# A change to a kernel

A Trainium2 kernel in Tile. Each change is traced through the code before it is run; then its result is given, and at the end why.

## The inputs

From the reference program:

~~~python
D_MODEL = 1024
BATCH = 1
SEQ = 512
DEPTH = 1
GRID_W = 64
CTX_LEN = 256
NA_HEADS = 8
NA_HEAD_DIM = 64
NA_WIDTH = NA_HEADS * NA_HEAD_DIM
NA_KH = 8
NA_KW = 16
NA_QB_W = 16
NA_KB_W = NA_QB_W + NA_KW
NA_NCB = GRID_W // NA_QB_W
HG_HEADS = 4
HG_DK = 128
HG_WIDTH = HG_HEADS * HG_DK
HG_CHUNK = 64
MIX_WIDTH = NA_WIDTH + HG_WIDTH
IN_COLS = 3 * NA_WIDTH + 5 * HG_WIDTH
PEER_HEADS = 8
PEER_NKEYS = 128
PEER_EXPERTS = PEER_NKEYS * PEER_NKEYS
PEER_TOPK = 16
PEER_DQ = 256
PEER_BLOCK = 128
N_MOD = 6
EPS = 1e-6
SB_HEADS = 8
SB_HEAD_DIM = 64
SB_WIDTH = SB_HEADS * SB_HEAD_DIM
MLA_HEADS = 8
MLA_NOPE_DIM = 64
MLA_ROPE_DIM = 32
MLA_V_DIM = 64
MLA_Q_RANK = 384
MLA_KV_RANK = 256
MLA_WIDTH = MLA_HEADS * MLA_V_DIM
MLA_QK_DIM = MLA_NOPE_DIM + MLA_ROPE_DIM
Q_BLOCK = 128
ROPE_BASE = 10000.0
SPLITS = (SB_WIDTH, SB_WIDTH, SB_WIDTH, SB_WIDTH,
          MLA_Q_RANK, MLA_KV_RANK, MLA_ROPE_DIM, MLA_WIDTH,
          D_MODEL, D_MODEL)
IN_WIDTH = int(sum(SPLITS))
def setup_inputs(seed=0):
    out = dict(first_inputs(seed))
    for name, value in second_inputs(seed + 1).items():
        if name != "x":
            out[name + "_2"] = value
    return out
def setup_inputs(seed=0):
    import zlib
    import numpy as np
    out = dict(_drawn_inputs(seed))
    spreads = {}
    factors = {'ctx': 2.833,
     'b_mod': 5.407,
     'norm1': 5.118,
     'norm2': 3.796,
     'na_rpb': 8.0,
     'hg_lb': 5.201,
     'hg_norm': 6.613,
     'b_ada_2': 8.0,
     'norm_gain_2': 8.0,
     'q_norm_gain_2': 8.0,
     'w_uq_2': 6.682,
     'kv_norm_gain_2': 8.0,
     'w_ukv_2': 3.224,
     'w_branch_b_2': 3.332,
     'final_norm_gain_2': 2.773}
    for name, (base, spread) in spreads.items():
        noise = np.random.default_rng([zlib.crc32(name.encode()), seed]).standard_normal(out[name].shape)
        drawn = base * np.exp(spread * noise) if base else spread * noise
        out[name] = jnp.asarray(drawn.astype(out[name].dtype))
    for name, factor in factors.items():
        out[name] = (out[name] * factor).astype(out[name].dtype)
    return out
~~~

## The kernel

This version passes the check below. Parts that the changes do not touch are left out, as marked.

~~~python
import math
from contextlib import ExitStack
import numpy as np
import concourse.bass as bass
import concourse.tile as tile
from concourse import mybir
from concourse.masks import make_identity
F32 = mybir.dt.float32
I32 = mybir.dt.int32
U32 = mybir.dt.uint32
AF = mybir.ActivationFunctionType
OP = mybir.AluOpType
AX = mybir.AxisListType
PSUM = bass.MemoryType.PSUM
P = 128
T = 512
L = 256
TC = T + L
D = 1024
KT = D // P
NB = T // P
EPS = 1e-6
NEG = -1e30
GW = 256
NA_W = ((0, 2), (0, 3), (1, 3), (2, 2))
def _cols(w, width=GW):
    k, n = w.shape
    return w.reshape(k // P, P, n // width, width).transpose(2, 1, 0, 3).reshape(n // width, P, (k // P) * width)
def _pcol(v):
    v = v.reshape(-1, v.shape[-1])
    return v.reshape(v.shape[0], -1, P).transpose(2, 0, 1).reshape(P, -1)
def _na_index():
    idx = []
# ... lines 34 to 38 left out
        r2 = np.arange(8)[None, :, None]
# ... lines 40 to 52 left out
def layout(i):
# ... lines 54 to 93 left out
    rope[64:, 0] = np.tile(inv, 4)
    rope[64:, 1] = np.tile(np.concatenate([-np.ones(16), np.ones(16)]), 2)
# ... lines 96 to 104 left out
    f["smask"] = np.concatenate([t >= s, t < s], axis=1).astype(np.float32)
    return {k: np.ascontiguousarray(v) for k, v in f.items()}
F32R = mybir.dt.float32r
DRAM = bass.MemoryType.DRAM
BF16 = mybir.dt.bfloat16
NDENSE = 3
NS = 6
NSP = 88
PRE = 52
GEN = 3
GR = 1
G0 = 4
G1 = G0 + GR * 4 * NDENSE
BORDER = (3, 0, 1, 2)
NLIST = 8
HOLD = (34, 44, 51)
LAST = 4
MOD_ORDER = (0, 5, 1, 6, 2, 7, 3, 4)
EARLY = 3
NAB = 3
def program(tc, a, out, tap=None):
    nc = tc.nc
    V, S, G, PE, DMA = nc.vector, nc.scalar, nc.gpsimd, nc.tensor, nc.sync
    top = ExitStack()
    def pool(es, name, bufs=1, space=None, side=None):
        kw = dict(name=name, bufs=bufs)
        if space is not None:
            kw["space"] = space
        if side is not None:
            kw["side"] = side
        if space is not DRAM:
            kw["reuse_waits"] = "tile"
        return es.enter_context(tc.tile_pool(**kw))
    def raw(t, off, dims):
        return bass.AP(tensor=t.tensor, offset=t.offset + off, ap=[t.ap[0]] + [list(d) for d in dims])
    def dbg(name, t):
        if tap is not None and name in tap:
            DMA.dma_start(tap[name], t)
# ... lines 143 to 145 left out
    ident = cp.tile([P, P], F32, name="ident")
    make_identity(nc, ident)
    ones = cp.tile([P, 2], F32, name="ones")
    V.memset(ones, 1.0)
    mhalf = cp.tile([P, 1], F32, name="mhalf")
    V.memset(mhalf, -0.5)
    vecs = cp.tile([P, 125], F32, name="vecs")
    n1T, ng2T, bmT, baT, qgT, kgT, lbT, n2T, nfT = (
        vecs[:, x:y] for x, y in ((0, 8), (8, 16), (16, 64), (64, 88), (88, 91), (91, 93), (93, 109), (109, 117), (117, 125)))
    cs = cp.tile([P, KT, 3], F32, name="cs")
# ... lines 156 to 158 left out
    def mm(ps, lhs, rhs, first=True, last=True):
        last_mm[0] = PE.matmul(ps, lhs, rhs, start=first, stop=last)
    class Split:
        def __init__(self, hi, lo):
            self.hi, self.lo = hi, lo
    class Chunks:
        def __init__(self, n):
            self.t = [None] * n
        def __getitem__(self, ix):
            return self.t[ix[1]][:, ix[2]]
    def split(src, hi, lo, ehi=None, elo=None):
        (ehi or S.copy)(hi, src)
        (elo or V.tensor_tensor)(lo, src, hi.bitcast(F32), op=OP.subtract)
    def wload(name, j, k=KT):
        his, los = [], []
        for k0 in range(0, k, 4):
            n = min(4, k - k0)
            r = wpool["w"].tile([P, 4, GW], F32, name="wr")[:, :n, :]
            DMA.dma_start(r.rearrange("p k n -> p (k n)"), a[name][j][:, k0 * GW:(k0 + n) * GW])
            hi = wpool["w"].tile([P, 4, GW], F32R, name="wh")[:, :n, :]
            lo = wpool["w"].tile([P, 4, GW], F32R, name="wl")[:, :n, :]
            split(r, hi, lo)
            his += [hi[:, i, :] for i in range(n)]
            los += [lo[:, i, :] for i in range(n)]
        return Split(his, los)
    def proj_T(ps, w, m0, m, x, n0, n, k=KT):
        ms, ns = slice(m0, m0 + m), slice(n0, n0 + n)
        for kt in range(k):
            mm(ps[:m, :n], w.hi[kt][:, ms], x.hi[:, kt, ns], kt == 0, False)
            mm(ps[:m, :n], w.hi[kt][:, ms], x.lo[:, kt, ns], False, False)
            mm(ps[:m, :n], w.lo[kt][:, ms], x.hi[:, kt, ns], False, kt == k - 1)
    def proj_N(ps, x, t0, w, n=GW, k=KT):
        ts = slice(t0, t0 + P)
        for kt in range(k):
            mm(ps[:, :n], x.hi[:, kt, ts], w.hi[kt][:, :n], kt == 0, False)
            mm(ps[:, :n], x.hi[:, kt, ts], w.lo[kt][:, :n], False, False)
            mm(ps[:, :n], x.lo[:, kt, ts], w.hi[kt][:, :n], False, kt == k - 1)
    def rsqrt_mean(dst, ss, n):
        w = ss.shape[-1]
        V.tensor_scalar(dst, ss, 1.0 / n, EPS, op0=OP.mult, op1=OP.add)
        G.tensor_tensor(dst, dst, mhalf.to_broadcast([P, w]), op=OP.pow)
    def rstd_of(src, scr):
        ss = sm.tile([P, 1], F32, name="ss")
        S.activation(scr, src, AF.Square, accum_out=ss)
        r = sm.tile([P, 1], F32, name="rstd")
        rsqrt_mean(r, ss, D)
        return r
    cvec = cp.tile([P, 3 * KT + 32], F32, name="cvec")
# ... lines 207 to 211 left out
    pick = cp.tile([P, 32], F32, name="pick")
    V.reduce_sum(pick, ident.rearrange("p (g c) -> p c g", g=4), axis=AX.X)
    modT = cp.tile([P, 9, KT], F32, name="modT")
    def gemv_rows(ps, w, k0):
        for i in range(4):
            mm(ps[32 * i:32 * i + 32, :], cvec[:, 3 * (k0 + i):3 * (k0 + i) + 32], w[:, i, :], k0 == 0, k0 == 4)
    def gemv_T(pl, ps_pool, wname, part, v, slot, bias, tag="pm", share=False):
        for h2 in range(2):
            ps = ps_pool.tile([P, 512], F32, name=tag)
            for h in range(2):
                hf = 2 * h2 + h
                for k0 in (0, 4):
                    w = wpool["w"].tile([P, 4, GW], F32, name="wr") if share else pl.tile([P, 4, GW], F32, name="wg", bufs=2)
                    DMA.dma_start(w.rearrange("p k n -> p (k n)"), a[wname][4 * part + hf][:, k0 * GW:(k0 + 4) * GW])
                    gemv_rows(ps[:, h * GW:(h + 1) * GW], w, k0)
            row = pl.tile([P, 512], F32, name="row", bufs=1)
            S.copy(row, ps)
            ps = ps_pool.tile([P, 512], F32, name=tag)[:, :KT].rearrange("p (k o) -> p k o", o=2)
# ... lines 230 to 232 left out
    def bcast(ps_pool, dst, colT):
        for hf in range(2):
            ps = ps_pool.tile([P, 512], F32, name="pm")
            for k in range(4):
                mm(ps[:, k * P:(k + 1) * P], colT[:, 4 * hf + k:4 * hf + k + 1].to_broadcast([P, P]), ident)
            S.copy(dst[:, hf * 512:(hf + 1) * 512], ps)
    def to_hT(srcs, x, off, A_, B_, tp, stg):
        n = len(srcs) * P
        for kt in range(KT):
            ps = tp.tile([P, 512], F32, name="tp")
            for j, s_ in enumerate(srcs):
                PE.transpose(ps[:, j * P:(j + 1) * P], s_[:, kt * P:(kt + 1) * P], ident)
            t = stg.tile([P, 512], F32, name="hf", bufs=2)
            S.activation(t[:, :n], ps[:, :n], AF.Identity, bias=B_[:, kt:kt + 1], scale=A_[:, kt:kt + 1])
            split(t[:, :n], x.hi[:, kt, off:off + n], x.lo[:, kt, off:off + n], V.tensor_copy, V.tensor_tensor)
    eY = ExitStack()
    yp = pool(eY, "yT", side="right")
    yT = yp.tile([P, KT, T], F32, name="yT")
    class Turns:
        def __init__(self, *pools):
            self.pools, self.n = pools, 0
        def tile(self, *args, **kw):
            self.n += 1
            return self.pools[self.n % len(self.pools)].tile(*args, **kw)
# ... lines 257 to 263 left out
    hT = Split(hp.tile([P, KT, TC], F32R, name="hTh"), hp.tile([P, KT, TC], F32R, name="hTl"))
    with ExitStack() as es:
        st = pool(es, "stage", 2)
        pg = pool(es, "pg", 1, PSUM)
        xs = []
        mrow = st.tile([P, 2 * D], F32, name="mrow", bufs=1)
        for i, j in enumerate(MOD_ORDER):
            if 1 <= i <= NB:
                t = st.tile([P, D], F32, name="xin", bufs=4)
                DMA.dma_start(t, a["x"][(i - 1) * P:i * P, :])
                xs.append(t)
            ps = pg.tile([P, 512], F32, name=f"pg{i % 2}")
            for k0 in (0, 4):
                w = st.tile([P, 4, GW], F32, name="wm", bufs=6)
# ... lines 278 to 280 left out
        for b in range(2):
            t = st.tile([P, D], F32, name="cin", bufs=2)
            DMA.dma_start(t, a["ctx"][b * P:(b + 1) * P, :])
            xs.append(t)
        pt = pg.tile([P, 2 * KT, 2], F32, name="pt")
        for j in range(2 * KT):
            mm(pt[:, j, :], mrow[:, j * P:(j + 1) * P], pick[:, 0:2])
        mx = [cp.tile([P, 2 * KT], F32, name=f"mx{v}") for v in range(2)]
# ... lines 289 to 291 left out
        for t in xs:
            scr = st.tile([P, D], F32, name="scr", bufs=2)
# ... lines 294 to 297 left out
    cosT = cp.tile([P, T], F32, name="cosT")
    with ExitStack() as eh:
        st = pool(eh, "ropes", 1)
        po32 = st.tile([P, T], I32, name="po32")
        DMA.dma_start(po32[64:P], a["pos"].to_broadcast([64, T]))
        rp = st.tile([P, 2], F32, name="rp")
        DMA.dma_start(rp, a["rope"])
        ang = st.tile([P, T], F32, name="ang")
# ... lines 306 to 309 left out
        PIB = 3.1415925
        for lo_, hi_, sh in ((96, P, 0.0), (64, 96, 0.25)):
            nf = st.tile([P, T], F32, name="nf")[lo_:hi_]
            ni = st.tile([P, T], I32, name="ni")[lo_:hi_]
# ... lines 314 to 329 left out
    kT = kvp.tile([P, 4, TC], F32, name="kT")
    vp = kvp.tile([P, 6, 512], F32, name="vp")
    lb0 = cp.tile([P, 8], F32, name="lb0")
    lb1 = cp.tile([P, 8], F32, name="lb1")
    z0, z1 = lbT[:, 0:8], lbT[:, 8:16]
    lm = sm.tile([P, 8], F32, name="lbm")
# ... lines 336 to 344 left out
    with ExitStack() as es:
        gp = pool(es, "gla")
        g2 = pool(es, "gla2", 2)
        lev = gp.tile([P, 7, P], I32, name="lev")
# ... lines 349 to 351 left out
        for p in range(2):
            Fs = [g2.tile([P, 2, TC], F32, name="F") for _ in range(2)]
            for d in range(2):
                w = wload("w_in", 8 + 2 * d + p)
                for h in range(2):
                    F_ = Fs[h]
                    for n0, n in ((0, T), (T, L)):
                        ps = pm.tile([P, 512], F32, name="pm")
# ... lines 360 to 365 left out
            for h in range(2):
                ps = pm.tile([P, 512], F32, name="pm")
                proj_T(ps, w, h * P, P, hT, 0, T)
                Qr = g2.tile([P, T], F32, name="Qr")
# ... lines 370 to 372 left out
            vn = gp.tile([P, 6, GW], F32, name="vn")
            w = wload("w_in", 12 + p)
            for t in range(6):
                ps = pm.tile([P, 512], F32, name="pm")
                proj_N(ps, hT, t * P, w)
                S.copy(vn[:, t, :], ps[:, :GW])
            hgnB = gp.tile([P, GW], F32, name="hgnB")
            DMA.dma_start(hgnB, a["hgn"][:, p * GW:(p + 1) * GW].to_broadcast([P, GW]))
            gs = gp.tile([P, NB, GW], F32, name="gs")
            w = wload("w_in", 14 + p)
            for t in range(NB):
                ps = pm.tile([P, 512], F32, name="pm")
# ... lines 385 to 388 left out
            for h in range(2):
                F_, Qr = Fs[h], Qrs[h]
                vh = vn[:, :, h * P:(h + 1) * P]
                K_ = g2.tile([P, 2, TC], F32, name="K")
                Q_ = g2.tile([P, 2, T], F32, name="Q")
# ... lines 394 to 396 left out
                A_ = g2.tile([P, NB, P], F32, name="A")
                K0 = g2.tile([P, T], F32, name="Kx")
                V.tensor_add(K0, K_[:, 0, :T], K_[:, 1, :T])
                ps = pA.tile([P, NB, P], F32, name="pA")
# ... lines 401 to 405 left out
                for k in range(7):
                    h_ = 1 << k
                    b2 = 2 * h_
                    Kx = g2.tile([P, T], F32, name="Kx")
# ... lines 410 to 413 left out
                    ps = pA.tile([P, NB, P], F32, name="pA")
# ... lines 415 to 423 left out
                    tn = gp.tile([P, 2, nt // 2], F32, name=f"tot{k}")
# ... lines 425 to 429 left out
                St = gp.tile([P, 2, NB, P], F32, name="St")
                for d in range(2):
                    chunks = [4, 5] + ([0, 1, 2] if d == 0 else [3, 2, 1])
                    kn = g2.tile([P, 5, P], F32, name="kn")
                    ps = pA.tile([P, NB, P], F32, name="pA")
                    ps2 = pA.tile([P, NB, P], F32, name="pA")
# ... lines 436 to 439 left out
                    ps = pA.tile([P, NB, P], F32, name="pA")
# ... lines 441 to 449 left out
                ss = sm.tile([P, NB], F32, name="hss")
                rs = sm.tile([P, NB], F32, name="hrs")
                scr = gp.tile([P, P], F32, name="hscr")
                po = pO.tile([P, NB, P], F32, name="pO")
# ... lines 454 to 461 left out
                yn = gp.tile([P, NB, P], F32, name="yn")
                for c in range(NB):
                    V.scalar_tensor_tensor(yn[:, c, :], po[:, c, :], rs[:, c:c + 1], gs[:, c, h * P:(h + 1) * P], op0=OP.mult, op1=OP.mult)
                ps = tp.tile([P, 512], F32, name="tp")
# ... lines 466 to 468 left out
    def vproj(j):
        w = wload("w_in", 4 + j)
        cs_ = slice(j * GW, (j + 1) * GW)
        for t in range(6):
            ps = pm.tile([P, 512], F32, name="pm")
# ... lines 474 to 477 left out
            vt = kvp.tile([P, GW], F32, name="vt", bufs=2)
# ... lines 479 to 483 left out
    def kproj(j):
        w = wload("w_in", 2 + j)
        for m in range(2):
            ps = pm.tile([P, 512], F32, name="pm")
            proj_T(ps, w, m * P, P, hT, 0, T)
            S.copy(kT[:, 2 * j + m, :T].rearrange("p (b r c) -> p b r c", r=8, c=16), ps.rearrange("p (r b c) -> p b r c", b=4, c=16))
            ps = pm.tile([P, 512], F32, name="pm")
            proj_T(ps, w, m * P, P, hT, T, L)
            S.copy(kT[:, 2 * j + m, T:], ps[:, :L])
# ... lines 493 to 496 left out
    with ExitStack() as es:
# ... lines 498 to 500 left out
        qT = np_.tile([P, 4, T], F32, name="qT")
        def qproj(j):
            w = wload("w_in", j)
            for m in range(2):
                ps = pm.tile([P, 512], F32, name="pm")
                proj_T(ps, w, m * P, P, hT, 0, T)
                S.mul(qT[:, 2 * j + m, :].rearrange("p (b r c) -> p b r c", r=8, c=16), ps.rearrange("p (r b c) -> p b r c", b=4, c=16), 0.125)
# ... lines 508 to 513 left out
        HH = [slice(0, 64), slice(64, P)]
        for hp2 in range(4):
            pv = pV.tile([P, 4, P], F32, name="pv")
            sums = n2.tile([P, 8], F32, name="sums")
            bts = []
            for hh in range(2):
                bt = n2.tile([P, 2304], F32, name="nab", bufs=NAB)
                DMA.dma_start(bt, a["nab"][2 * hp2 + hh])
                bts.append(bt)
            for qb in (0, 1, 3, 2):
# ... lines 524 to 527 left out
                pss = [pS.tile([P, 1024], F32, name="pS") for _ in range(2)]
# ... lines 529 to 532 left out
                for hh in range(2):
                    sc = n2.tile([P, 640], F32, name="sc", bufs=4)
                    mx_ = sm.tile([P, 1], F32, name="mx")
# ... lines 536 to 538 left out
                    pT = n2.tile([P, 5, P], F32, name="pT", bufs=4)
                    gw = 4 if nk == 2 else 3
                    for g0 in range(0, nk + 2, gw):
                        m = min(gw, nk + 2 - g0)
                        pt = tp.tile([P, 512], F32, name="tp")
# ... lines 544 to 554 left out
            rs_ = pm.tile([P, 512], F32, name="pm")
# ... lines 556 to 558 left out
            rn = n2.tile([P, T], F32, name="rn")
# ... lines 560 to 564 left out
            if hp2 < 3:
                part = 2 + hp2
                gemv_T(gv, pm, "w_mod", part, 0, part, bmT[:, part * 8:part * 8 + 8])
        V.scalar_tensor_tensor(modT[:, 4, :], modT[:, 4, :], 1.0, n2T, op0=OP.add, op1=OP.mult)
    dbg("yT", yT)
    eH.close()
    ND = NDENSE
    nd = ND * P
    dpx = pool(top, "dramx", 1, DRAM)
    x1d = dpx.tile([NB, P, D], F32, name="x1d")
# ... lines 575 to 577 left out
    h2T = Split(hq.tile([P, KT, T], F32R, name="h2h"), hq.tile([P, KT, T], F32R, name="h2l"))
    eM = ExitStack()
    dp = pool(eM, "dram", 1, DRAM)
    gd = dp.tile([32, P, ND * 4, P], F32, name="gd")
    sd = dp.tile([NSP, P, ND * P], F32, name="sd")
    mp = pool(eM, "mid")
    gt2T = modT[:, 5, :]
    h2g = {b: mp.tile([P, D], F32, name=f"h2_{b}") for b in range(ND, NB)}
    idx = {b: mp.tile([P, P], I32, name=f"idx{b}") for b in range(ND, NB)}
    gate = {b: mp.tile([P, P], F32, name=f"gate{b}") for b in range(ND, NB)}
    selT = [mp.tile([P, 3, P], F32, name=f"selT{b}") for b in range(ND)]
    ior = mp.tile([P, P], F32, name="ior")
    def h2_of(b, x):
        t = h2g[b] if b in h2g else st.tile([P, D], F32, name="h2t")
        r = rstd_of(x, t)
        V.scalar_tensor_tensor(t, x, r, A2, op0=OP.mult, op1=OP.mult)
        V.tensor_add(t, t, B2)
        c0 = b * P
        for g in range(2):
            ps = tp.tile([P, 512], F32, name="tp").rearrange("p (k c) -> p k c", k=4)
            for k in range(4):
                kt = 4 * g + k
                PE.transpose(ps[:, k, :], t[:, kt * P:(kt + 1) * P], ident)
            hi, lo = (x_[:, 4 * g:4 * g + 4, c0:c0 + P] for x_ in (h2T.hi, h2T.lo))
            S.copy(hi, ps)
            V.tensor_tensor(lo, ps, hi.bitcast(F32), op=OP.subtract)
    sbuf = pool(eM, "sbufS", NS)
    pS = pool(eM, "pS3", 2, PSUM)
    with ExitStack() as es:
        st = pool(es, "stage2", 2)
        tp = pool(es, "tp2a", 2, PSUM)
        pm = pool(es, "pm2a", 3, PSUM)
        A2 = st.tile([P, D], F32, name="A2", bufs=1)
        B2 = st.tile([P, D], F32, name="B2", bufs=1)
        yS = Split(st.tile([P, KT, T], F32R, name="yh", bufs=1), st.tile([P, KT, T], F32R, name="yl", bufs=1))
        gt1 = st.tile([P, D], F32, name="gt1", bufs=1)
        bcast(pm, gt1, modT[:, 2, :])
        xt = [st.tile([P, D], F32, name=f"x{b}", bufs=1) for b in range(NB)]
# ... lines 616 to 619 left out
        for j in range(4):
# ... lines 621 to 625 left out
            for b in range(NB):
                ps = pm.tile([P, 512], F32, name="pm")
                proj_N(ps, yS, b * P, w)
                t = st.tile([P, GW], F32, name="t1")
# ... lines 630 to 636 left out
    def s_part(e, elo=None):
        u_ = wpool["w"].tile([P, KT, P], F32, name="wr")
        DMA.dma_start(u_.rearrange("p a b -> p (a b)"), a["uT"][e])
        hi = wpool["w"].tile([P, KT, P], F32R, name="wh")
        lo = wpool["w"].tile([P, KT, P], F32R, name="wl")
        split(u_, hi, lo, S.copy, elo)
        ps = pS.tile([P, 512], F32, name="pS3")
        for kt in range(KT):
            mm(ps[:, :nd], hi[:, kt, :], h2T.hi[:, kt, :nd], kt == 0, False)
            mm(ps[:, :nd], hi[:, kt, :], h2T.lo[:, kt, :nd], False, False)
            mm(ps[:, :nd], lo[:, kt, :], h2T.hi[:, kt, :nd], False, kt == KT - 1)
        r = sbuf.tile([P, nd], F32, name="S")
        S.activation(r, ps[:, :nd], AF.Gelu)
        return r
    for e in range(EARLY):
        DMA.dma_start(sd[e], s_part(e, V.tensor_tensor))
    ug = pool(eM, "uvg", 1)
    nfB = ug.tile([P, D], F32, name="nfB")
    DMA.dma_start(nfB, a["rows"][0:1, :].to_broadcast([P, D]))
    S.activation(nfB, nfB, AF.Square)
    gt2 = ug.tile([P, D], F32, name="gt2")
    acc = {b: ug.tile([P, D], F32, name=f"pacc{b}") for b in range(ND, NB)}
    eU = ExitStack()
    up = pool(eU, "uv", 4)
    ux = pool(eU, "uvx", 1)
    dts = {b: ux.tile([P, P], F32, name=f"dts{b}") for b in range(ND, NB)}
    for b in acc:
        V.memset(acc[b], 0.0)
    GRP = 2
    def gather(b, j0):
        tl = []
        for j in range(j0, j0 + GRP):
            uv = up.tile([P, 2 * D], F32, name="uv")
            G.indirect_dma_start(out=uv, out_offset=None, in_=a["uv"], in_offset=bass.IndirectOffsetOnAxis(ap=idx[b][:, j:j + 1], axis=0))
            V.scalar_tensor_tensor(uv[:, :D], uv[:, :D], 1.0, h2g[b], op0=OP.mult, op1=OP.mult, accum_out=dts[b][:, j:j + 1])
            tl.append(uv)
        ds_ = dts[b][:, j0:j0 + GRP]
        S.activation(ds_, ds_, AF.Gelu)
        V.tensor_mul(ds_, ds_, gate[b][:, j0:j0 + GRP])
        for j in range(j0, j0 + GRP):
            V.scalar_tensor_tensor(acc[b], tl[j - j0][:, D:], dts[b][:, j:j + 1], acc[b], op0=OP.mult, op1=OP.add)
    todo = [(b, j0) for b in range(ND, NB) for j0 in range(0, P, GRP)]
    prog = [0]
    def run_gather(upto):
        for k in range(prog[0], min(upto, len(todo))):
            gather(*todo[k])
        prog[0] = max(prog[0], upto)
    eR = ExitStack()
    tp = pool(eR, "tp2", 1, PSUM)
    pm = pool(eR, "pm2", 4, PSUM)
    rb = pool(eR, "routeb")
    r2 = rb
    keysT = rb.tile([P, 16, P], F32, name="keysT")
    DMA.dma_start(keysT.rearrange("p a b -> p (a b)"), a["keysT"])
    ior32 = rb.tile([P, P], I32, name="ior32")
    G.iota(ior32, pattern=[[1, P]], base=0, channel_multiplier=0)
    V.tensor_copy(ior, ior32)
    iob = rb.tile([P, 16, 16], BF16, name="iob")
    V.tensor_copy(iob, ior[:, :16, None].to_broadcast([P, 16, 16]))
    zer = rb.tile([P, P], F32, name="zer")
    V.memset(zer, 0.0)
    def top16(src, w, val, pos):
        t = r2.tile([P, P], F32, name="mr", bufs=1)[:, :w]
        V.max(val[:, 0:8], src)
        V.max_index(pos[:, 0:8], val[:, 0:8], src)
        V.match_replace(t, val[:, 0:8], src, -3e38)
        V.max(val[:, 8:16], t)
        V.max_index(pos[:, 8:16], val[:, 8:16], t)
    REG = ((0, 1, 16, 0), (1, 3, 8, 16), (4, 4, 4, 40), (8, 8, 1, 56))
    svs = [rb.tile([P, 16, 16], F32, name=f"sv{b}") for b in range(NB)]
    sis = [rb.tile([P, 16, 16], U32, name=f"si{b}") for b in range(NB)]
    def routing(b):
        sv, si = svs[b], sis[b]
        sif = r2.tile([P, 8, 2, 16], BF16, name="sif")
        V.tensor_copy(sif.rearrange("p a b c -> p (a b) c"), si)
        cand = r2.tile([P, 8, 64], F32, name="cand")
# ... lines 713 to 717 left out
        tv = r2.tile([P, 8, 16], F32, name="tv")
        ti = r2.tile([P, 8, 16], U32, name="ti")
# ... lines 720 to 723 left out
        for lim in (16, 40, 56):
            m_ = rb.tile([P, P], U32, name=f"msk{lim}")
            V.tensor_scalar(m_, tp_, lim, None, op0=OP.is_ge)
            ms.append(m_)
        ab = r2.tile([P, 2, P], F32, name="ab")
        V.memset(ab[:, 0], 0.0)
        V.tensor_copy(ab[:, 1], tp_)
        for i, (sh, sub, msk) in enumerate(((3, 1.0, 7), (2, 6.0, 3))):
            u = rb.tile([P, P], U32, name="du")
            f_ = rb.tile([P, P], F32, name="df")
# ... lines 734 to 736 left out
            u = rb.tile([P, P], U32, name="du")
            f_ = rb.tile([P, P], F32, name="df")
# ... lines 739 to 741 left out
        f_ = rb.tile([P, P], F32, name="df")
# ... lines 743 to 745 left out
        abb = r2.tile([P, 2, 8, 16], BF16, name="abb")
        V.tensor_copy(abb.rearrange("p s h k -> p s (h k)"), ab)
        sel = []
        for s_ in range(2):
            eq = r2.tile([P, 8, 16, 16], BF16, name="eq", bufs=1)
            V.tensor_tensor(eq, abb[:, s_][:, :, None, :].to_broadcast([P, 8, 16, 16]), iob[:, None].to_broadcast([P, 8, 16, 16]), op=OP.is_equal)
            V.tensor_tensor(eq, eq, sif[:, :, s_, :][:, :, :, None].to_broadcast([P, 8, 16, 16]), op=OP.mult)
            for w in (8, 4, 2):
                V.tensor_tensor(eq[:, :, 0:w, :], eq[:, :, 0:w, :], eq[:, :, w:2 * w, :], op=OP.add)
            t = r2.tile([P, 8, 16], F32, name=f"sel{s_}")
            V.tensor_tensor(t, eq[:, :, 0, :], eq[:, :, 1, :], op=OP.add)
            sel.append(t.rearrange("p a b -> p (a b)"))
        tm = r2.tile([P, 8, 16], F32, name="tm")
        V.tensor_tensor(tm, tv, tv[:, :, 0:1].to_broadcast([P, 8, 16]), op=OP.subtract)
        S.activation(tm, tm, AF.Exp)
        ts_ = r2.tile([P, 8], F32, name="ts")
        V.reduce_sum(ts_, tm, axis=AX.X)
        V.reciprocal(ts_, ts_)
        gt_ = gate[b] if b in gate else r2.tile([P, P], F32, name="gt_")
        V.tensor_tensor(gt_.rearrange("p (h k) -> p h k", k=16), tm, ts_[:, :, None].to_broadcast([P, 8, 16]), op=OP.mult)
        if b in idx:
            V.scalar_tensor_tensor(sel[0], sel[0], 128.0, sel[1], op0=OP.mult, op1=OP.add)
            V.tensor_copy(idx[b], sel[0])
        else:
            ps = tp.tile([P, 512], F32, name="tp").rearrange("p (k c) -> p k c", k=4)
            with tc.issue_after(after[HOLD[b]].ins):
                for j, t in enumerate((sel[0], sel[1], gt_)):
                    PE.transpose(ps[:, j, :], t, ident)
            S.copy(selT[b], ps[:, :3, :])
    for j in range(8):
        qT = r2.tile([P, 2, T], F32, name="pqT", bufs=2)
        w = wload("wq", j)
        for m in range(2):
            ps = pm.tile([P, 512], F32, name="pm")
# ... lines 780 to 782 left out
        for i in BORDER:
            ps = pm.tile([P, 512], F32, name="pm")
            for m in range(2):
                mm(ps[:, m * P:(m + 1) * P], qT[:, m, i * P:(i + 1) * P], keysT[:, 2 * j + m, :])
            sc = r2.tile([P, 2, P], F32, name="rsc", bufs=NLIST)
# ... lines 788 to 799 left out
    after = {}
    for e in range(EARLY, PRE):
        DMA.dma_start(sd[e], s_part(e))
        after[e] = last_mm[0]
    for b in BORDER:
        routing(b)
    run_gather(G0)
    eR.close()
    with ExitStack() as es:
# ... lines 809 to 811 left out
        for b in range(ND):
            i1_, i2_, g_ = (selT[b][:, k, :] for k in range(3))
            for tg in range(4):
                for e in range(PRE + GEN * (4 * b + tg), PRE + GEN * (4 * b + tg + 1)):
                    DMA.dma_start(sd[e], s_part(e))
                stg = gg.tile([P, P, 32], F32, name="stg")
                for t8 in range(0, 32, 8):
                    ts = slice(tg * 32 + t8, tg * 32 + t8 + 8)
                    bc = lambda z: z[:, ts][:, :, None].to_broadcast([P, 8, P])
                    iob8 = ior[:, None, :].to_broadcast([P, 8, P])
                    Rh = oh.tile([P, 8, P], F32, name="Rh")
                    ri = V.tensor_tensor(Rh, iob8, bc(i1_), op=OP.is_equal)
                    Lq = oh.tile([P, 8, P], F32, name="Lq")
# ... lines 825 to 831 left out
                    for t4 in range(0, 8, 4):
                        ps = pG.tile([P, 4, P], F32, name="pG")
# ... lines 834 to 852 left out
    with ExitStack() as es:
        d2 = pool(eU, "dense2", 2)
        tail = []
        def v_part(bl, z):
            n, Wh, Wl, vh, vl = z
            for b in bl:
                bs = slice(b * P, (b + 1) * P)
                for hf in range(2):
                    hs = slice(hf * 512, (hf + 1) * 512)
                    mm(po[b, hf], Wh[:, bs], vh[:, hs], n == 0, False)
                    mm(po[b, hf], Wh[:, bs], vl[:, hs], False, False)
                    mm(po[b, hf], Wl[:, bs], vh[:, hs], False, n == P - 1)
        pO = pool(es, "pO3", 1, PSUM)
        po = {(b, hf): pO.tile([P, 512], F32, name=f"po{b}_{hf}") for b in range(ND) for hf in range(2)}
        Gt = None
        for n, e in enumerate(order):
            if e >= NSP and fresh:
                Ss[fresh[0]] = s_part(fresh[0], V.tensor_tensor)
                fresh.pop(0)
            if e < NSP:
                Ss[e] = d2.tile([P, nd], F32, name="Sr")
                DMA.dma_start(Ss[e], sd[e])
            if e % 4 == 0:
                Gt = d2.tile([P, ND * 4, 4, 32], F32, name="Gt")
                DMA.dma_start(Gt.rearrange("p a b c -> p (a b c)"), gd[e // 4].rearrange("p a b -> p (a b)"))
            v_ = wpool["w"].tile([P, D], F32, name="wr")
            DMA.dma_start(v_, a["uv"][e * P:(e + 1) * P, D:])
            vh = wpool["w"].tile([P, D], F32R, name="wh")
            vl = wpool["w"].tile([P, D], F32R, name="wl")
            split(v_, vh, vl)
            W = d2.tile([P, nd], F32, name="W")
            Sv = Ss.pop(e)
            wi = V.tensor_mul(W.rearrange("p (a c) -> p a c", c=32), Sv.rearrange("p (a c) -> p a c", c=32), Gt[:, :, e % 4, :])
            Wh = d2.tile([P, nd], F32R, name="Wh", bufs=LAST)
            Wl = d2.tile([P, nd], F32R, name="Wl", bufs=LAST)
            split(W, Wh, Wl, S.copy, V.tensor_tensor)
            tail.append((n, Wh, Wl, vh, vl))
            if n < P - LAST:
                v_part(range(ND), tail.pop())
            with tc.issue_after(wi.ins):
                run_gather(G1 + (len(todo) - G1) * (n + 1) // (P - 10))
            if n == 40:
                for hf in range(2):
                    ps = pS.tile([P, 512], F32, name="pS3")
                    for k in range(4):
                        mm(ps[:, k * P:(k + 1) * P], gt2T[:, 4 * hf + k:4 * hf + k + 1].to_broadcast([P, P]), ident)
                    S.copy(gt2[:, hf * 512:(hf + 1) * 512], ps)
        for b in range(ND):
            for z in tail:
# ... lines 902 to 905 left out
        xt = [xp.tile([P, D], F32, name=f"x{b}") for b in range(NB)]
        rr = xp.tile([P, NB, 2], F32, name="rr")
        for b in list(range(ND, NB)) + list(range(ND)):
            DMA.dma_start(xt[b], x1d[b])
            t = uf.tile([P, D], F32, name="fin", bufs=2)
            if b < ND:
                for hf in range(2):
                    sl = slice(hf * 512, (hf + 1) * 512)
                    V.tensor_mul(t[:, sl], po[b, hf], gt2[:, sl])
            else:
                V.tensor_mul(t, acc[b], gt2)
            V.tensor_add(xt[b], xt[b], t)
            ss = uf.tile([P, 2], F32, name="ss2", bufs=2)
            sq = uf.tile([P, D], F32, name="xsq", bufs=1)
# ... lines 920 to 925 left out
            t = uf.tile([P, D], F32, name="xs3", bufs=2)
            V.tensor_scalar_mul(t, xt[b], rr[:, b, 1:2])
            for g in range(2):
                ps = pS.tile([P, 512], F32, name="pS3").rearrange("p (k c) -> p k c", k=4)
                hf = uf.tile([P, 4, P], F32, name="hf", bufs=2)
# ... lines 931 to 937 left out
    with ExitStack() as es:
        bp = pool(es, "b2")
        hT = h2T
        smask = bp.tile([P, 2, P], F32, name="smask")
        DMA.dma_start(smask.rearrange("p a b -> p (a b)"), a["smask"])
        cmask = bp.tile([P, T], F32, name="cmask")
        DMA.dma_start(cmask, a["cmask"])
        oa = Split(bp.tile([P, 4, T], F32R, name="oah"), Chunks(4))
        obp = pool(es, "ob", side="right")
        ob = Split(obp.tile([P, 4, T], F32R, name="obh"), Chunks(4))
        eL = ExitStack()
        lp = pool(eL, "lat", side="right")
        cq = Split(lp.tile([P, 3, T], F32R, name="cqh"), Chunks(3))
        ck = Split(lp.tile([P, 2, T], F32R, name="ckh"), Chunks(2))
        kpe = lp.tile([P, T], F32, name="kpe")
# ... lines 953 to 956 left out
        def silu_proj(pool_, wname, j0):
            res = []
            for j in range(2):
                w = wload(wname, j0 + j)
                for m in range(2):
                    ps = pm.tile([P, 512], F32, name="pm")
                    proj_T(ps, w, m * P, P, hT, 0, T)
                    z = pool_.tile([P, T], F32, name="z", bufs=5)
                    S.activation(z, ps, AF.Sigmoid)
                    V.tensor_mul(z, z, ps)
                    res.append(z)
            return res
        def gate_out(pv, z, pool_, o, c):
            V.tensor_mul(z, pv.rearrange("p a b -> p (a b)"), z)
            o.lo.t[c] = pool_.tile([P, T], F32R, name="z", bufs=5)
            split(z, o.hi[:, c, :], o.lo.t[c], S.copy, V.tensor_tensor)
        def finish(pool_, prs, qb, pv, vt, hp2):
            pTs = []
            nkt = qb + 1
            for hh in range(2):
                pT = pool_.tile([P, 4, P], F32, name="pT", bufs=2)
                pt = tp.tile([P, 512], F32, name="tp")
# ... lines 979 to 987 left out
        def rope_into(dst, ps):
            t = lp.tile([P, T], F32, name="ropet")
            V.tensor_mul(dst[64:96], ps[64:96], cosT[64:96])
            V.tensor_mul(t[64:96], ps[96:P], cosT[96:P])
            V.tensor_add(dst[64:96], dst[64:96], t[64:96])
        with ExitStack() as eB:
            sp = pool(eB, "sb")
            qT = sp.tile([P, 4, T], F32, name="bqT")
            kT = sp.tile([P, 4, T], F32, name="bkT")
            vn = sp.tile([P, 4, 512], F32, name="bvn")
            zero = sp.tile([P, 1], F32, name="zero")
            V.memset(zero, 0.0)
            for j in range(2):
                w = wload("w_sb", 4 + j)
                for t in list(range(ND, NB)) + list(range(ND)):
                    ps = pm.tile([P, 512], F32, name="pm")
                    proj_N(ps, hT, t * P, w)
                    S.copy(vn[:, t, j * GW:(j + 1) * GW], ps[:, :GW])
            for j in (0, 2, 1, 3):
                w = wload("w_sb", j)
                for m in range(2):
                    ps = pm.tile([P, 512], F32, name="pm")
# ... lines 1010 to 1016 left out
            for hp2 in range(4):
                pv = pV.tile([P, 4, P], F32, name="pv")
                for qb in range(NB):
                    n = (qb + 1) * P
                    pss = [pS.tile([P, 512], F32, name="pS") for _ in range(2)]
# ... lines 1022 to 1024 left out
                    for ps in pss:
                        be = bb.tile([P, T], F32, name="be")
                        om = bb.tile([P, T + 8], F32, name="om")
# ... lines 1028 to 1038 left out
        for j in reversed(range(3)):
            w = wload("w_lat", j)
            for m in range(2):
                ps = pm.tile([P, 512], F32, name="pm")
                proj_T(ps, w, m * P, P, hT, 0, T)
                if 2 * j + m < 5:
                    t = lp.tile([P, T], F32, name="cr", bufs=6)
# ... lines 1046 to 1049 left out
        for c0, n, gain, dst in ((3, 2, kgT, ck), (0, 3, qgT, cq)):
            ps = pS.tile([P, 512], F32, name="pS")
            for c in range(n):
                sq = lp.tile([P, T], F32, name="ropet")
# ... lines 1054 to 1056 left out
            ssq = lp.tile([P, 8], F32, name="ssq")
# ... lines 1058 to 1060 left out
            rc = lp.tile([P, 8], F32, name="rc")
            rsqrt_mean(rc, ssq, n * P)
            rb_ = pS.tile([P, 512], F32, name="pS")
            for b in range(NB):
                mm(rb_[:, b * P:(b + 1) * P], rc[:, 2 * b:2 * b + 1].to_broadcast([P, P]), ident)
            for c in range(n):
                t = cr[c0 + c]
                V.scalar_tensor_tensor(t, t, gain[:, c:c + 1], rb_, op0=OP.mult, op1=OP.mult)
                dst.lo.t[c] = lp.tile([P, T], F32R, name="cr", bufs=6)
                split(t, dst.hi[:, c, :], dst.lo.t[c], S.copy, V.tensor_tensor)
        zb = silu_proj(obp, "w_gate", 0)
        with ExitStack() as en:
            nf2 = pool(en, "nf").tile([P, D], F32, name="nf2")
# ... lines 1074 to 1078 left out
        qm = ml.tile([P, 8, T], F32, name="qm")
        km = ml.tile([P, 8, T], F32, name="km")
        vm = ml.tile([P, 4, 512], F32, name="vm")
        for j in range(2):
            w = wload("w_uk", j, 2)
            for m in range(2):
                h = 4 * j + 2 * m
                ps = pm.tile([P, 512], F32, name="pm")
# ... lines 1087 to 1090 left out
        for j in range(4):
            w = wload("w_uq", j, 3)
            for m in range(2):
                h = 2 * j + m
                ps = pm.tile([P, 512], F32, name="pm")
# ... lines 1096 to 1098 left out
        for j in range(2):
            w = wload("w_uv", j, 2)
            for t in range(NB):
                ps = pm.tile([P, 512], F32, name="pm")
# ... lines 1103 to 1106 left out
        ga = gap_.tile([P, KT, T], F32, name="ga")
        with ExitStack() as em:
            mb = pool(em, "mlab", 3)
            SC = 1.0 / math.sqrt(96)
            for hp2 in range(4):
                pv = pV.tile([P, 4, P], F32, name="pv")
                for qb in range(NB):
                    n = (qb + 1) * P
                    prs = []
                    for hh in range(2):
                        h = 2 * hp2 + hh
                        ps = pS.tile([P, 512], F32, name="pS")
                        mm(ps[:, :n], qm[0:96, h, qb * P:(qb + 1) * P], km[0:96, h, :n])
                        pr = mb.tile([P, T], F32, name="pr")
                        mx_ = sm.tile([P, 1], F32, name="mx")
                        V.tensor_tensor_reduce(out=pr[:, :n], in0=ps[:, :n], in1=cmask[:, T - n:], scale=1.0, scalar=NEG, op0=OP.add, op1=OP.max, accum_out=mx_)
                        V.tensor_scalar_mul(mx_, mx_, -SC)
                        sum_ = sm.tile([P, 1], F32, name="sum")
# ... lines 1125 to 1131 left out
        for j in range(4):
            w = wload("w_gate", 2 + j)
            for m in range(2):
                ps = pm.tile([P, 512], F32, name="pm")
                proj_T(ps, w, m * P, P, hT, 0, T)
                S.copy(ga[:, 2 * j + m, :], ps)
        with ExitStack() as ef:
            fp = pool(ef, "fin", 2)
            gateB = fp.tile([P, D], F32, name="gateB", bufs=1)
            bcast(pm, gateB, modT[:, 8, :])
            mg = Split(fp.tile([P, KT, T], F32R, name="mgh", bufs=1), fp.tile([P, KT, T], F32R, name="mgl", bufs=1))
            for j in range(4):
                wg = wload("w_gate", 6 + j)
                gb = []
                for m in range(2):
                    c = 2 * j + m
                    ps = pm.tile([P, 512], F32, name="pm")
                    proj_T(ps, wg, m * P, P, hT, 0, T)
                    g = fp.tile([P, T], F32, name="gb")
# ... lines 1151 to 1153 left out
                for wn, o, gs in (("w_a", oa, [ga[:, 2 * j, :], ga[:, 2 * j + 1, :]]), ("w_b", ob, gb)):
                    wy = wload(wn, j, 4)
                    for m in range(2):
                        ps = pm.tile([P, 512], F32, name="pm")
# ... lines 1158 to 1163 left out
            fnB = fp.tile([P, D], F32, name="fnB", bufs=1)
            DMA.dma_start(fnB, a["rows"][1:2, :].to_broadcast([P, D]))
            def o2(b, j, w):
                ps = pm.tile([P, 512], F32, name="pm")
                proj_N(ps, mg, b * P, w)
                t = fp.tile([P, GW], F32, name="t1")
                sl = slice(j * GW, (j + 1) * GW)
                V.tensor_mul(t, ps[:, :GW], gateB[:, sl])
                V.tensor_add(xt[b][:, sl], xt[b][:, sl], t)
# ... lines 1173 to 1177 left out
            for b in range(NB):
                o2(b, 3, w)
                scr = fp.tile([P, D], F32, name="fscr", bufs=1)
# ... lines 1181 to 1185 left out
def kernel(**inputs):
# ... lines 1187 to 1191 left out
    for name, arr in host.items():
        arrays[f"in_{name}_dram"] = arr
        args[name] = nc.dram_tensor(f"in_{name}_dram", arr.shape, mybir.dt.from_np(arr.dtype), kind="ExternalInput").ap()
    out = nc.dram_tensor("out_0_dram", (T, D), F32, kind="ExternalOutput").ap()
# ... lines 1196 to 1200 left out
~~~

## The check

Each version is built for the chip and then run in the instruction-level simulator with its race detector on. The run must end, and the outputs must be finite and agree with the reference within bounds. A version can fail by a data race, a semaphore race, a deadlock, NaN or inf, wrong values, a read of memory that it has not written, or a refusal by the build. The simulator fills memory that was never written with NaN and refuses most reads of bytes that still belong to an earlier tile. Tile gives a tile its slot at its first write; tiles of one tag take their slots in the order in which the code first writes them, while other ready work may be reordered; a deadlock over slots is found when the kernel is built.

## Change 1, to the kernel above

~~~diff
--- before.py
+++ after.py
@@ -114,9 +114,10 @@
 GEN = 3
 GR = 1
 G0 = 4
-G1 = G0 + GR * 4 * NDENSE
+G1 = G0 + 11
 BORDER = (3, 0, 1, 2)
 NLIST = 8
+XG = 32
 HOLD = (34, 44, 51)
 LAST = 4
 MOD_ORDER = (0, 5, 1, 6, 2, 7, 3, 4)
@@ -569,7 +570,9 @@
     dbg("yT", yT)
     eH.close()
     ND = NDENSE
-    nd = ND * P
+    nd = ND * P - XG
+    NTG = nd // 32
+    XS = P // XG
     dpx = pool(top, "dramx", 1, DRAM)
     x1d = dpx.tile([NB, P, D], F32, name="x1d")
     eWB = ExitStack()
@@ -578,20 +581,27 @@
     h2T = Split(hq.tile([P, KT, T], F32R, name="h2h"), hq.tile([P, KT, T], F32R, name="h2l"))
     eM = ExitStack()
     dp = pool(eM, "dram", 1, DRAM)
-    gd = dp.tile([32, P, ND * 4, P], F32, name="gd")
-    sd = dp.tile([NSP, P, ND * P], F32, name="sd")
+    gd = dp.tile([32, P, NTG, P], F32, name="gd")
+    sd = dp.tile([NSP, P, nd], F32, name="sd")
     mp = pool(eM, "mid")
     gt2T = modT[:, 5, :]
-    h2g = {b: mp.tile([P, D], F32, name=f"h2_{b}") for b in range(ND, NB)}
-    idx = {b: mp.tile([P, P], I32, name=f"idx{b}") for b in range(ND, NB)}
-    gate = {b: mp.tile([P, P], F32, name=f"gate{b}") for b in range(ND, NB)}
+    XB = ND - 1
+    r0 = P - XG
+    ncol = {b: P for b in range(ND, NB)}
+    ncol[XB] = XG
+    h2g = {b: mp.tile([P, D], F32, name=f"h2_{b}") for b in ncol}
+    idx = {b: mp.tile([P, n], I32, name=f"idx{b}") for b, n in ncol.items()}
+    gate = {b: mp.tile([P, n], F32, name=f"gate{b}") for b, n in ncol.items()}
     selT = [mp.tile([P, 3, P], F32, name=f"selT{b}") for b in range(ND)]
     ior = mp.tile([P, P], F32, name="ior")
     def h2_of(b, x):
-        t = h2g[b] if b in h2g else st.tile([P, D], F32, name="h2t")
+        t = h2g[b] if b >= ND else st.tile([P, D], F32, name="h2t")
         r = rstd_of(x, t)
         V.scalar_tensor_tensor(t, x, r, A2, op0=OP.mult, op1=OP.mult)
         V.tensor_add(t, t, B2)
+        if b == XB:
+            for g in range(XS):
+                DMA.dma_start(h2g[b][g * XG:(g + 1) * XG, :], t[r0:P, :])
         c0 = b * P
         for g in range(2):
             ps = tp.tile([P, 512], F32, name="tp").rearrange("p (k c) -> p k c", k=4)
@@ -659,7 +669,8 @@
     eU = ExitStack()
     up = pool(eU, "uv", 4)
     ux = pool(eU, "uvx", 1)
-    dts = {b: ux.tile([P, P], F32, name=f"dts{b}") for b in range(ND, NB)}
+    acc[XB] = ux.tile([P, D], F32, name="paccx")
+    dts = {b: ux.tile([P, n], F32, name=f"dts{b}") for b, n in ncol.items()}
     for b in acc:
         V.memset(acc[b], 0.0)
     GRP = 2
@@ -675,7 +686,7 @@
         V.tensor_mul(ds_, ds_, gate[b][:, j0:j0 + GRP])
         for j in range(j0, j0 + GRP):
             V.scalar_tensor_tensor(acc[b], tl[j - j0][:, D:], dts[b][:, j:j + 1], acc[b], op0=OP.mult, op1=OP.add)
-    todo = [(b, j0) for b in range(ND, NB) for j0 in range(0, P, GRP)]
+    todo = [(b, j0) for b, n in ncol.items() for j0 in range(0, n, GRP)]
     prog = [0]
     def run_gather(upto):
         for k in range(prog[0], min(upto, len(todo))):
@@ -761,9 +772,17 @@
         ts_ = r2.tile([P, 8], F32, name="ts")
         V.reduce_sum(ts_, tm, axis=AX.X)
         V.reciprocal(ts_, ts_)
-        gt_ = gate[b] if b in gate else r2.tile([P, P], F32, name="gt_")
+        gt_ = gate[b] if b >= ND else r2.tile([P, P], F32, name="gt_")
         V.tensor_tensor(gt_.rearrange("p (h k) -> p h k", k=16), tm, ts_[:, :, None].to_broadcast([P, 8, 16]), op=OP.mult)
-        if b in idx:
+        if b == XB:
+            xf = r2.tile([P, P], F32, name="xf")
+            xi = r2.tile([P, P], I32, name="xi")
+            V.scalar_tensor_tensor(xf[r0:P], sel[0][r0:P], 128.0, sel[1][r0:P], op0=OP.mult, op1=OP.add)
+            V.tensor_copy(xi[r0:P], xf[r0:P])
+            for g in range(XS):
+                DMA.dma_start(idx[b][g * XG:(g + 1) * XG, :], xi[r0:P, g * XG:(g + 1) * XG])
+                DMA.dma_start(gate[b][g * XG:(g + 1) * XG, :], gt_[r0:P, g * XG:(g + 1) * XG])
+        if b >= ND:
             V.scalar_tensor_tensor(sel[0], sel[0], 128.0, sel[1], op0=OP.mult, op1=OP.add)
             V.tensor_copy(idx[b], sel[0])
         else:
@@ -811,7 +830,7 @@
         pG = pool(es, "pG", 4, PSUM)
         for b in range(ND):
             i1_, i2_, g_ = (selT[b][:, k, :] for k in range(3))
-            for tg in range(4):
+            for tg in range(min(4, NTG - 4 * b)):
                 for e in range(PRE + GEN * (4 * b + tg), PRE + GEN * (4 * b + tg + 1)):
                     DMA.dma_start(sd[e], s_part(e))
                 stg = gg.tile([P, P, 32], F32, name="stg")
@@ -873,18 +892,19 @@
                 Ss[e] = d2.tile([P, nd], F32, name="Sr")
                 DMA.dma_start(Ss[e], sd[e])
             if e % 4 == 0:
-                Gt = d2.tile([P, ND * 4, 4, 32], F32, name="Gt")
+                Gt = d2.tile([P, NTG, 4, 32], F32, name="Gt")
                 DMA.dma_start(Gt.rearrange("p a b c -> p (a b c)"), gd[e // 4].rearrange("p a b -> p (a b)"))
             v_ = wpool["w"].tile([P, D], F32, name="wr")
             DMA.dma_start(v_, a["uv"][e * P:(e + 1) * P, D:])
             vh = wpool["w"].tile([P, D], F32R, name="wh")
             vl = wpool["w"].tile([P, D], F32R, name="wl")
             split(v_, vh, vl)
-            W = d2.tile([P, nd], F32, name="W")
+            W = d2.tile([P, ND * P], F32, name="W")
+            G.memset(W[:, nd:], 0.0)
             Sv = Ss.pop(e)
-            wi = V.tensor_mul(W.rearrange("p (a c) -> p a c", c=32), Sv.rearrange("p (a c) -> p a c", c=32), Gt[:, :, e % 4, :])
-            Wh = d2.tile([P, nd], F32R, name="Wh", bufs=LAST)
-            Wl = d2.tile([P, nd], F32R, name="Wl", bufs=LAST)
+            wi = V.tensor_mul(W[:, :nd].rearrange("p (a c) -> p a c", c=32), Sv.rearrange("p (a c) -> p a c", c=32), Gt[:, :, e % 4, :])
+            Wh = d2.tile([P, ND * P], F32R, name="Wh", bufs=LAST)
+            Wl = d2.tile([P, ND * P], F32R, name="Wl", bufs=LAST)
             split(W, Wh, Wl, S.copy, V.tensor_tensor)
             tail.append((n, Wh, Wl, vh, vl))
             if n < P - LAST:
@@ -898,6 +918,9 @@
                         mm(ps[:, k * P:(k + 1) * P], gt2T[:, 4 * hf + k:4 * hf + k + 1].to_broadcast([P, P]), ident)
                     S.copy(gt2[:, hf * 512:(hf + 1) * 512], ps)
         for b in range(ND):
+            if b == XB:
+                for hf in range(2):
+                    mm(po[b, hf][r0:P, :], pick[:, :XG], acc[b][:, hf * 512:(hf + 1) * 512], False, False)
             for z in tail:
                 v_part((b,), z)
         eU.close()
~~~

### Trace

1. The hunks, in order.
 - Constants: `G1 = G0 + 11` (15, was 16) and `XG = 32`.
 - Sizes: `nd` is 352 (was 384), `NTG` is 11, `XS` is 4.
 - Scratch in DRAM: `gd` becomes [32, 128, 11, 128] and `sd` becomes [88, 128, 352].
 - `mid`: `h2g`, `idx`, `gate` gain an entry for `XB` = 2, with 32 columns in the last two. `h2_of` adds four DMAs from `t[96:128]`.
 - `uvx`: `acc[2]` and a narrower `dts[2]`. `todo` is extended.
 - `routing`: new tiles `xf` and `xi`, eight DMAs, and tests on `b >= ND`.
 - Generation loop: `range(min(4, NTG - 4 * b))` trips.
 - Dense loop: `Gt` has 11 groups; `W`, `Wh`, `Wl` stay 384 wide, with a GpSimd memset of columns 352 to 383.
 - Before the tail: two matmuls of `pick[:, :XG]` with `acc[2]` into `po[2, hf][96:128]`.

2. Mapping of the moved tokens. Tokens 96 to 127 of block 2 go to the gather path. For g = 0, 1, 3 the copies fill partitions 0–31, 32–63 and 96–127 of `h2g[2]` with the same 32 rows. `idx[2]` at partition 32g+r holds picks 32g to 32g+31 of token 96+r, and `gate[2]` uses the same slices. Four groups of 32 picks make 128, so each pick is used once. `xi` is written at `[r0:P]` before those DMAs read it, and the index is formed before the `else` branch transposes `sel[0]`, which is left unchanged for b = 2. This mapping holds.

3. Does any other test on these dictionaries now misfire for b = 2? `h2_of` tests `b >= ND`, so block 2 still uses `h2t`. `gt_` uses `b >= ND`, so a full [128, 128] tile exists for the reshape. `if b >= ND` leaves `selT[2]` to be written. The final loop takes `po` when `b < ND`. None of them misfires.

4. Gathers. `todo` has 64 entries for block 3 and then 16 for block 2, 80 in all. In the dense loop, n = 0 asks for 15 + 65·1//118 = 15, n = 63 for 15 + 65·64//118 = 50, and n = 117 for 80. Everything is issued by n = 117, before the added matmuls. `acc[2]` is memset by `for b in acc` and closed over by `eU`, which closes after the tail. Tile orders its last VectorE write before the TensorE read.

5. The added matmuls. `pick` is the sum of `ident` over four groups, so pick[p, c] is 1 where p % 32 = c. With K = 128, M = 32, N = 512, the product sums the four partial rows of each token. Its output starts at partition 96, a legal column tile; `gemv_rows` writes such starts with the same columns count. One output is one 2 KiB bank. The flags are `False, False`: does it add? The Trainium skill's page on PSUM says that a matmul without `first_mm` adds where the written bit is set. The bit was set at n = 0, when `v_part` wrote all 128 partitions with start. Hence `W` must cover all 384 columns, which it does; columns 352 to 383 are zero. The sum lands on zeros there, and the last tail entry still carries the stop flag.

6. `G.memset(W[:, nd:], 0.0)` writes SBUF, which GpSimd may do. `V.tensor_mul` writes `W[:, :352]` as 11 groups of 32; `Sv` is [128, 352] and `Gt[:, :, e % 4, :]` is [128, 11, 32]. Shapes agree. `split` reads all of `W` after both writers, under Tile's dependencies.

7. `gd`. One row of `gd[e // 4]` is 11·128 = 1408 elements, and `Gt` holds 11·4·32 = 1408. The generation loop runs tg = 0..3 for b = 0 and 1, and tg = 0..2 for b = 2, giving 4·b + tg = 0..10, eleven columns. The store itself is in lines 834 to 852, left out. The trip count matches the eleven groups.

8. `sd`, which that same loop also fills. What writes each row?
 - `for e in range(EARLY): DMA.dma_start(sd[e], ...)` writes 0, 1, 2.
 - `for e in range(EARLY, PRE)` writes 3 to 51.
 - `for e in range(PRE + GEN * (4 * b + tg), PRE + GEN * (4 * b + tg + 1))` writes three rows a trip. First trip, b = 0, tg = 0: 52, 53, 54. Middle, b = 1, tg = 1 (index 5): 67, 68, 69. Last before the change, b = 2, tg = 3 (index 11): 85, 86, 87, which ends exactly at `NSP` = 88.
 
 Now index 11 never runs. The last trip is index 10: 82, 83, 84. Rows 85, 86 and 87 lose their only printed writer.

9. Are those rows still read? `NSP = 88` is not in the diff. The dense loop has `if e < NSP: Ss[e] = d2.tile(...)` followed by `DMA.dma_start(Ss[e], sd[e])`. For e = 85, 86 and 87 the condition is true. `if e >= NSP and fresh` computes an entry from `fresh`; the lines that build `order` and `fresh` are left out. `order` must give 128 values of n for `n == P - 1` to be reached, and each of the 128 expert rows contributes once, so 85 to 87 are among them. Even if `Ss` held them, the `e < NSP` branch would overwrite the entry from `sd`. The load therefore takes 3·128·352 floats that nothing wrote.

10. What follows from that load? Unwritten memory is NaN in the simulator. If the load went through, `Sv` would be NaN, the product with `Gt` would be NaN even where the gate is zero, and `W` would carry it into every `po`. The DMA from unwritten `sd` comes first and that NaN would be its consequence.

11. Remaining places. Space grows by about 4 KiB in `mid`, 4 KiB in `uvx` and 1 KiB in `routeb`, and the total cannot be formed from the printed lines. The 352-wide matmuls of `s_part` stay within a bank. The four DMAs from `t[96:128]` read after `V.tensor_add(t, t, B2)` and are tracked.

12. Weighing. The fold-back through `pick`, the zero columns of `W` and the index layout hold. The fault certain on every schedule is that the generation loop dropped from 12 trips to 11 while it also had to fill `sd` up to `NSP`, so `sd[85]` to `sd[87]` are loaded unwritten. A space refusal is possible but has no support in a sum. The forecast is a read of never-written memory, with a NaN report of the same fault as the alternative.

Verdict before the run: it reads memory that it has not written, or goes out of bounds (chance of passing: 3 in 100).

### Result

The version produced NaN or inf.

~~~text
NonfiniteError: sd_4190 has 45056 nan elements, 100%
~~~

## Trying a fix

Steps 8 and 9 found this. The 45056 NaN elements of `sd_4190` are 128·352, one whole row of `sd`, such as the unwritten 85, 86 or 87. Eleven trips of `GEN` = 3 give 33 rows, so `PRE` must be 88 − 33 = 55, keeping `NSP` a multiple of four.

~~~diff
--- before.py
+++ after.py
@@ -111,5 +111,5 @@
 NS = 6
 NSP = 88
-PRE = 52
+PRE = 55
 GEN = 3
 GR = 1
~~~

Rows 0 to 2, 3 to 54 and 55 to 87 now get one writer each, and all three `HOLD` entries still name keys of `after`. No tile is added, so space is unchanged. The three extra `s_part` calls run before `routing` and use the same rings. The remaining risk is a second fault in the dense tail, such as the matmuls with `pick` or the left-out `gd` store, which the NaN stop may have hidden. That risk weighs less than the mapping that holds. Chance of passing: 85 in 100.

The patched version passed the check.

The run confirms the cause and the patch; the patched version was not run on a chip. The patch cures the fault, since `sd` now has a writer for each row up to 87. The cause's "so `PRE` must be 88 − 33 = 55" is too strong: with `PRE` left at 52, a separate loop that stores rows 85 to 87 before the dense loop would also give each row a writer. Three `s_part` calls move ahead of `routing`; no part of the change is given up.

## Why change 1 failed

The deciding rule is arithmetic in the code: each row below `NSP` that the dense loop loads needs a writer, and the generation loop supplies `GEN` rows a trip after `PRE`. In the earlier passing kernel the twelfth trip protected these lines: 52 + 36 = 88.

A chip would be harmed as well: by the code, `Ss[85]` to `Ss[87]` would hold whatever DRAM held in place of the activations, giving wrong output. That is not run.

The trace in hindsight. The forecast named a read of never-written memory, with the NaN report as the alternative; the checker reported the NaN. Steps 8 and 9 decided it. Step 9 rests in part on the left-out lines that build `order`; the result confirms that at least one such row was read. Step 7 rests on a left-out store to `gd`. Step 11 left space open: the patched version keeps the same added tiles and builds, so that doubt is settled. The fold through `pick`, the zeroed columns of `W` and the index copies also stand in the patched version.

To carry over. When a change shortens a loop that also fills a scratch tensor as a side job, recompute the last row it writes from the new trip count and compare it with the bound the reader uses, here `PRE` + `GEN`·trips against `NSP`.
